# A change to a kernel

A Trainium2 kernel in Tile for eight cores. Each change is traced through the code before it is run; then its result is given, and at the end why.

## The reference

~~~python
import math
import jax, jax.numpy as jnp
from jax import lax
import numpy as np
D_MODEL = 2048
BATCH = 1
SEQ = 256
DEPTH = 1
CHUNK = 64
EPS = 1e-6
ATTN_WIDTH = D_MODEL // 2
HEAD_DIM = 64
N_Q_HEADS = ATTN_WIDTH // HEAD_DIM
N_KV_HEADS = max(1, N_Q_HEADS // 8)
Q_PER_KV = N_Q_HEADS // N_KV_HEADS
WINDOW = 128
WINDOW_CHUNKS = max(1, WINDOW // CHUNK)
KEY_BLOCK = WINDOW_CHUNKS * CHUNK
RET_WIDTH = D_MODEL - ATTN_WIDTH
RET_HEAD_DIM = 256
N_RET_HEADS = RET_WIDTH // RET_HEAD_DIM
D_FF = 4 * D_MODEL
KV_WIDTH = N_KV_HEADS * HEAD_DIM
IN_COLS = ATTN_WIDTH + 2 * KV_WIDTH + 4 * RET_WIDTH
N_MOD = 6
kernel_name = "hybrid_swa_sink_retention_block"
def _alibi_slopes(n_heads):
    return np.array([2.0 ** (-8.0 * (h + 1) / n_heads) for h in range(n_heads)], dtype=np.float32)
def _retention_log_gammas(n_heads):
    return np.log(1.0 - 2.0 ** (-5.0 - np.arange(n_heads, dtype=np.float64))).astype(np.float32)
def rmsnorm(x, g):
    xf = x.astype(jnp.float32)
    y = xf * lax.rsqrt(jnp.mean(xf * xf, axis=-1, keepdims=True) + EPS)
    return (y * g.astype(jnp.float32)).astype(x.dtype)
def modulate(h, shift, scale):
    return h * (1.0 + scale[:, None, :]) + shift[:, None, :]
def _band(t, n_chunks):
    parts = []
    for w in range(WINDOW_CHUNKS - 1, -1, -1):
        shifted = jnp.pad(t, ((0, 0), (w, 0), (0, 0), (0, 0), (0, 0)))[:, :n_chunks]
        parts.append(shifted)
    return jnp.concatenate(parts, axis=2)
def sliding_window_attention(q, k, v, sinks):
    b, t = q.shape[0], q.shape[1]
    n_chunks = t // CHUNK
    qc = q.reshape(b, n_chunks, CHUNK, N_KV_HEADS, Q_PER_KV, HEAD_DIM)
    kb = _band(k.reshape(b, n_chunks, CHUNK, N_KV_HEADS, HEAD_DIM), n_chunks)
    vb = _band(v.reshape(b, n_chunks, CHUNK, N_KV_HEADS, HEAD_DIM), n_chunks)
    scores = jnp.einsum('bcqhgd,bckhd->bchgqk', qc, kb).astype(jnp.float32) * (HEAD_DIM ** -0.5)
    q_pos = (WINDOW_CHUNKS - 1) * CHUNK + np.arange(CHUNK)
    k_pos = np.arange(KEY_BLOCK)
    dist = jnp.asarray(np.abs(q_pos[:, None] - k_pos[None, :]).astype(np.float32))
    slopes = jnp.asarray(_alibi_slopes(N_Q_HEADS)).reshape(N_KV_HEADS, Q_PER_KV)
    scores = scores - slopes[:, :, None, None] * dist
    key_chunk = jnp.arange(n_chunks)[:, None] - (WINDOW_CHUNKS - 1) + jnp.asarray(k_pos // CHUNK)[None, :]
    valid = (key_chunk >= 0)[None, :, None, None, None, :]
    scores = jnp.where(valid, scores, jnp.float32(-1e30))
    s = sinks.astype(jnp.float32).reshape(N_KV_HEADS, Q_PER_KV)[None, None, :, :, None, None]
    m = jnp.maximum(jnp.max(scores, axis=-1, keepdims=True), s)
    p = jnp.exp(scores - m)
    probs = p / (jnp.sum(p, axis=-1, keepdims=True) + jnp.exp(s - m))
    out = jnp.einsum('bchgqk,bckhd->bcqhgd', probs.astype(v.dtype), vb)
    return out.reshape(b, t, N_Q_HEADS * HEAD_DIM)
def retention(q, k, v):
    b, t = q.shape[0], q.shape[1]
    n_chunks = t // CHUNK
    f32 = jnp.float32
    def to_chunks(a):
        return a.astype(f32).reshape(b, n_chunks, CHUNK, N_RET_HEADS, RET_HEAD_DIM).transpose(1, 0, 3, 2, 4)
    qc, kc, vc = to_chunks(q), to_chunks(k) * (RET_HEAD_DIM ** -0.5), to_chunks(v)
    log_g = jnp.asarray(_retention_log_gammas(N_RET_HEADS))
    idx = jnp.arange(CHUNK, dtype=f32)
    intra_decay = jnp.exp(log_g[:, None, None] * jnp.abs(idx[:, None] - idx[None, :]))
    cross_decay = jnp.exp(log_g[:, None] * (idx + 1.0))
    state_decay = jnp.exp(log_g[:, None] * (CHUNK - 1.0 - idx))
    chunk_decay = jnp.exp(log_g * CHUNK)
    def step(state, xs):
        qi, ki, vi = xs
        a = jnp.einsum('bhqd,bhkd->bhqk', qi, ki) * intra_decay[None]
        o = jnp.einsum('bhqk,bhkv->bhqv', a, vi)
        o = o + jnp.einsum('bhqd,bhdv->bhqv', qi, state) * cross_decay[None, :, :, None]
        state = state * chunk_decay[None, :, None, None] + jnp.einsum(
            'bhkd,bhkv->bhdv', ki * state_decay[None, :, :, None], vi)
        return state, o
    s0 = jnp.zeros((b, N_RET_HEADS, RET_HEAD_DIM, RET_HEAD_DIM), f32)
    _, outs = lax.scan(step, s0, (qc, kc, vc))
    return outs.transpose(1, 0, 3, 2, 4).reshape(b, t, N_RET_HEADS, RET_HEAD_DIM)
def head_group_norm(y, g):
    mu = jnp.mean(y, axis=-1, keepdims=True)
    var = jnp.mean(jnp.square(y - mu), axis=-1, keepdims=True)
    yn = (y - mu) * lax.rsqrt(var + EPS)
    return yn.reshape(y.shape[0], y.shape[1], -1) * g.astype(jnp.float32)
def setup_float32(seed: int = 0) -> dict:
    key = jax.random.key(0)
    ks = jax.random.split(key, 16)
    f32 = jnp.float32
    nrm = lambda k, shape, s: jax.random.normal(k, shape, f32) * s
    return {
        "x": nrm(ks[0], (BATCH, SEQ, D_MODEL), 1.0),
        "c": nrm(ks[1], (BATCH, D_MODEL), 1.0),
        "w_ada": nrm(ks[2], (DEPTH, D_MODEL, N_MOD * D_MODEL), 0.5 * D_MODEL ** -0.5),
        "b_ada": nrm(ks[3], (DEPTH, N_MOD * D_MODEL), 0.01),
        "g_mix": 1.0 + nrm(ks[4], (DEPTH, D_MODEL), 0.02),
        "w_in": nrm(ks[5], (DEPTH, D_MODEL, IN_COLS), D_MODEL ** -0.5),
        "beta_attn": 1.0 + nrm(ks[6], (DEPTH, ATTN_WIDTH), 0.02),
        "sinks": nrm(ks[7], (DEPTH, N_Q_HEADS), 1.0),
        "g_ret": 1.0 + nrm(ks[8], (DEPTH, RET_WIDTH), 0.02),
        "w_out": nrm(ks[9], (DEPTH, D_MODEL, D_MODEL), D_MODEL ** -0.5),
        "g_ffn": 1.0 + nrm(ks[10], (DEPTH, D_MODEL), 0.02),
        "w1": nrm(ks[11], (DEPTH, D_MODEL, D_FF), D_MODEL ** -0.5),
        "w2": nrm(ks[12], (DEPTH, D_FF, D_MODEL), D_FF ** -0.5),
        "g_final": 1.0 + nrm(ks[13], (D_MODEL,), 0.02),
    }
def reference_float32(x, c, w_ada, b_ada, g_mix, w_in, beta_attn, sinks, g_ret, w_out, g_ffn, w1, w2, g_final):
    b, t, _ = x.shape
    for layer in range(DEPTH):
        mod = c @ w_ada[layer] + b_ada[layer]
        sh1, sc1, gt1, sh2, sc2, gt2 = jnp.split(mod, N_MOD, axis=-1)
        h = modulate(rmsnorm(x, g_mix[layer]), sh1, sc1)
        proj = h @ w_in[layer]
        cuts = np.cumsum([ATTN_WIDTH, KV_WIDTH, KV_WIDTH, RET_WIDTH, RET_WIDTH, RET_WIDTH])
        qa, ka, va, qr, kr, vr, gr = jnp.split(proj, cuts, axis=-1)
        ya = sliding_window_attention(
            qa.reshape(b, t, N_Q_HEADS, HEAD_DIM),
            ka.reshape(b, t, N_KV_HEADS, HEAD_DIM),
            va.reshape(b, t, N_KV_HEADS, HEAD_DIM),
            sinks[layer]) * beta_attn[layer]
        yr = retention(qr.reshape(b, t, N_RET_HEADS, RET_HEAD_DIM),
                       kr.reshape(b, t, N_RET_HEADS, RET_HEAD_DIM),
                       vr.reshape(b, t, N_RET_HEADS, RET_HEAD_DIM))
        yr = (jax.nn.silu(gr.astype(jnp.float32)) * head_group_norm(yr, g_ret[layer])).astype(x.dtype)
        y = jnp.concatenate([ya.astype(x.dtype), yr], axis=-1) @ w_out[layer]
        x = x + gt1[:, None, :] * y
        h2 = modulate(rmsnorm(x, g_ffn[layer]), sh2, sc2)
        f = jnp.square(jax.nn.relu(h2 @ w1[layer])) @ w2[layer]
        x = x + gt2[:, None, :] * f
    return rmsnorm(x, g_final)
_drawn_inputs = setup_float32
def setup_float32(seed=0):
    import zlib
    import numpy as np
    out = dict(_drawn_inputs(seed))
    spreads = {}
    factors = {'b_ada': 2.878,
     'g_mix': 5.408,
     'beta_attn': 25.723,
     'sinks': 8.0,
     'g_ret': 38.336,
     'g_ffn': 18.901,
     'g_final': 7.88}
    for name, (base, spread) in spreads.items():
        noise = np.random.default_rng([zlib.crc32(name.encode()), seed]).standard_normal(out[name].shape)
        drawn = base * np.exp(spread * noise) if base else spread * noise
        out[name] = __import__('jax').numpy.asarray(drawn.astype(out[name].dtype))
    for name, factor in factors.items():
        out[name] = (out[name] * factor).astype(out[name].dtype)
    return out
def setup_inputs():
    return {k: jnp.asarray(v).astype(jnp.bfloat16) for k, v in setup_float32(0).items()}
def reference(**inputs):
    out = reference_float32(**{k: v.astype(jnp.float32) for k, v in inputs.items()})
    return jax.tree.map(lambda v: v.astype(jnp.bfloat16), out)
~~~

## The kernel

This version passes the check below.

~~~python
import numpy as np
import ml_dtypes
import concourse.bass as bass
from concourse import mybir
from concourse.kernels.custom_comms.operand import DstId, remote_transfer
from concourse.libnrt import PhysicalAddress
from concourse.replica_groups import get_dma_mask_from_physical, logical_to_physical_core_id
BF = mybir.dt.bfloat16
F32 = mybir.dt.float32
ALU = mybir.AluOpType
ACTF = mybir.ActivationFunctionType
AX = mybir.AxisListType
CORES = ("core_a", "core_b", "hbm")
EPS = 1e-6
def input_shard_spec():
    return {
        "w_out": (None, None, CORES),
        "w1": (None, None, CORES),
        "w2": (None, CORES, None),
        "g_ffn": (None, CORES),
        "g_final": (CORES,),
    }
def _slopes():
    slopes = np.array([2.0 ** (-8.0 * (h + 1) / 16) for h in range(16)], dtype=np.float32)
    return -np.repeat(slopes.reshape(8, 2), 64, axis=1).reshape(8, 128, 1)
def _decay():
    log_g = np.log(1.0 - 2.0 ** (-5.0 - np.arange(4, dtype=np.float64))).astype(np.float32)
    k = np.arange(256)[:, None]
    q = np.arange(256)[None, :]
    out = np.zeros((8, 128, 2, 128), np.float32)
    for r in range(8):
        h, p = r // 2, r % 2
        m = np.exp(log_g[h].astype(np.float64) * np.abs(q - k)) * (k // 64 <= q // 64) / 16.0
        m = m[:, 128 * p:128 * p + 128]
        out[r] = m.reshape(2, 128, 128).transpose(1, 0, 2)
    return out.astype(ml_dtypes.bfloat16)
def kernel(tc, ins, outs):
    nc = tc.nc
    slope_d = nc.inline_tensor(_slopes(), "slope_tab")
    decay_d = nc.inline_tensor(_decay(), "decay_tab")
    ident_d = nc.inline_tensor(np.eye(128, dtype=ml_dtypes.bfloat16), "ident_tab")
    x, w_ada, w_in = ins["x"], ins["w_ada"], ins["w_in"]
    out = outs[0]
    with tc.sbuf_pool(name="sb", bufs=1) as sb, tc.psum_pool(name="ps", bufs=7) as ps, tc.manual_schedule():
        def T(shape, dt, name):
            return sb.tile(shape, dt, name=name)
        def bank(dt=F32):
            return ps.tile([128, 512 if dt == F32 else 1024], dt, name="bank", tag="bank")
        def peer(arm, rank):
            phys = logical_to_physical_core_id(arm.logical - arm.logical % 8 + rank, arm.node_id_4)
            return PhysicalAddress.from_phys(phys, node_id=arm.node_id_4), get_dma_mask_from_physical(int(arm) % 128, phys)
        def arms():
            for arm in tc.SwitchCoreId([mybir.EngineType.Pool], n=256):
                yield arm, arm.logical % 8
        scratch = ps.tile([128, 512], F32, name="scratch", tag="scratch", bufs=1)
        V, S, G, P = nc.vector, nc.scalar, nc.gpsimd, nc.tensor
        S.preload_act_table_set("natural_log_exp_and_others")
        epsc = T([128, 1], F32, "epsc")
        V.memset(epsc[:], EPS)
        def rsqrt(dst, src, scale):
            S.activation(dst, src, ACTF.Ln, bias=epsc[0:dst.shape[0], :], scale=scale)
            S.activation(dst, dst, ACTF.Exp, scale=-0.5)
        busy = T([128, 512], BF, "busy")
        V.memset(busy[:], 0.0)
        def warm(n, cols=512):
            for _ in range(n):
                P.matmul(scratch[:, 0:cols], busy[:, 0:128], busy[:, 0:cols], start=True, stop=True)
        modr = T([128, 8, 2, 2], F32, "modr")
        d1 = T([128, 12, 128], BF, "d1")
        d2 = T([128, 3, 256], F32, "d2")
        ya = T([128, 8, 256], BF, "ya")
        yr = T([128, 8, 2, 128], BF, "yr")
        uu = T([128, 8, 2, 258], BF, "uu")
        ssr = T([8, 2, 256], BF, "ssr")
        fr0 = [T([128, 8, 128], BF, f"fr0{h}") for h in range(2)]
        fr1a = T([128, 8, 128], BF, "fr1a")
        fr1c = T([128, 8, 64], BF, "fr1c")
        fr1b = T([128, 8, 64], BF, "fr1b")
        fin = [T([128, 8, 132], F32, f"fin{t}") for t in range(2)]
        xs = T([128, 2, 2048], BF, "xs")
        ad1 = sb.tile([128, 16, 2, 256], BF, name="ad1", tag="tA")
        wi = sb.tile([128, 3, 16, 256], BF, name="wi", tag="tB")
        wo = T([128, 16, 256], BF, "wo")
        ad2a = sb.tile([128, 2, 16, 256], BF, name="ad2a", tag="tC")
        ad2b = T([128, 2, 16, 256], BF, "ad2b")
        w1 = T([128, 16, 1024], BF, "w1s")
        with tc.collective(
            replica_groups=[list(range(8))],
            shared_outs=[t[:] for t in (modr, d1, d2, ya, yr, uu, ssr, fr0[0], fr0[1], fr1a, fr1c, fr1b, fin[0], fin[1])],
            sems=17,
        ) as cc:
            sems = list(cc.sems)
            queue = []
            def hold(name, *insts):
                for i_ in insts:
                    tc.add_manual_dep(named[name], i_.ins.name, mybir.DependencyInfo(mybir.DependencyClass.Sync, mybir.DependencyReason.DATA))
            named = {}
            def load(name, dst, src, depth=4):
                ins = nc.sync.dma_start(out=dst, in_=src).ins
                if len(queue) >= depth:
                    tc.add_manual_dep(ins, queue[-depth].name, mybir.DependencyInfo(mybir.DependencyClass.Sync, mybir.DependencyReason.DATA))
                if name not in ("gretb", "decay", "xo"):
                    queue.append(ins)
                named[name] = ins
            for t in range(2):
                load(f"x{t}", xs[:, t, :], x[0, 128 * t:128 * t + 128, :])
            allp = nc.partition_id()
            pid = apid = gpid = allp
            par, hd, ghd = pid % 2, pid // 2, pid // 2
            wa = w_ada[0].rearrange("(k p) (m c) -> p k m c", p=128, m=6)
            for v in (1, 0):
                for kk in range(4):
                    load(f"ad1{v}{kk}", ad1[:, 4 * kk:4 * kk + 4, v, :], wa[:, 4 * kk:4 * kk + 4, v, bass.ds(pid * 256, 256)])
            wv = w_in[0].rearrange("(k p) c -> p k c", p=128)
            offs = [1280 + par * 2048 + hd * 256, 2304 + par * 2048 + hd * 256, par * 1024 + hd * (1 - par) * 256]
            def load_wi(b):
                for kk in range(4):
                    load(f"wi{b}{kk}", wi[:, b, 4 * kk:4 * kk + 4, :], wv[:, 4 * kk:4 * kk + 4, bass.ds(offs[b], 256)])
            alibi = T([128, 448], F32, "alibi")
            decay = T([128, 2, 128], BF, "decay")
            pick = T([128, 128], F32, "pick")
            nsl = T([128, 1], F32, "nsl")
            xo = T([128, 2, 256], BF, "xo")
            gretb = T([128, 256], BF, "gretb")
            load_wi(2)
            load_wi(0)
            load_wi(1)
            wov = ins["w_out"][0].rearrange("(k p) c -> p k c", p=128)
            for kk in range(4):
                load(f"wo{kk}", wo[:, 4 * kk:4 * kk + 4, :], wov[:, 4 * kk:4 * kk + 4, :])
            load("gretb", gretb[:], ins["g_ret"][0:1, bass.ds(hd * 256, 256)].broadcast_to([128, 256]))
            load("decay", decay[:], decay_d[:, :, :, :].rearrange("r p a b -> r p (a b)")[bass.ds(pid, 1)].rearrange("r p (a b) -> (r p) a b", a=2))
            def load_ada(i):
                m = (2, 4, 3, 5)[i]
                for kk in range(4):
                    load(f"ad2{i}{kk}", (ad2a, ad2b)[i // 2][:, i % 2, 4 * kk:4 * kk + 4, :], wa[:, 4 * kk:4 * kk + 4, m, bass.ds(pid * 256, 256)])
            for i in range(3):
                load_ada(i)
            w1v = ins["w1"][0].rearrange("(r j p) c -> p j r c", j=2, p=128)
            w1j = w1[:].rearrange("p (r j) c -> p j r c", j=2)
            for i in range(4):
                for kk in range(4):
                    j, h = kk // 2, kk % 2
                    load(f"w1{i}{kk}", w1j[:, j, 4 * h:4 * h + 4, 256 * i:256 * i + 256], w1v[:, j, 4 * h:4 * h + 4, 256 * i:256 * i + 256])
            rows = T([48, 128], BF, "rows")
            rows2 = T([16, 128], BF, "rows2")
            ident32 = T([128, 128], F32, "ident32")
            ident = T([128, 128], BF, "ident")
            bt = ins["b_ada"][0].rearrange("(m r q) -> m r q", m=6, r=8)
            V.memset(rows[:], 0.0)
            V.memset(rows2[:], 0.0)
            S.dma_start(out=rows[0:16, :], in_=ins["c"][0].rearrange("(k p) -> k p", p=128))
            S.dma_start(out=ident[:], in_=ident_d[:, :])
            for m in range(2):
                S.dma_start(out=rows[32 + 2 * m:34 + 2 * m, :], in_=bt[m, bass.ds(apid, 1), :].rearrange("r (j q) -> (r j) q", j=2))
            S.dma_start(out=rows[16:32, :], in_=ins["g_mix"][0].rearrange("(k p) -> k p", p=128))
            gfinb = T([128, 256], BF, "gfinb")
            sink = T([128, 1], BF, "sink")
            bias5 = T([128, 256], BF, "bias5")
            G.memset(bias5[:], 0.0)
            G.dma_start(out=bias5[0:1, :], in_=ins["b_ada"][0:1, bass.ds(gpid * 256 + 5 * 2048, 256)])
            for i, m in enumerate((2, 4, 3)):
                G.dma_start(out=rows2[2 * i:2 * i + 2, :], in_=bt[m, bass.ds(gpid, 1), :].rearrange("r (j q) -> (r j) q", j=2))
            G.tensor_copy(xo[:, 0, :], xs[:, 0, bass.ds(gpid * 256, 256)])
            G.dma_start(out=rows2[8:10, :], in_=ins["g_ffn"][0].rearrange("(j q) -> j q", j=2))
            G.dma_start(out=rows2[10:11, :], in_=ins["beta_attn"][0:1, bass.ds(gpid * 128, 128)])
            for s in range(2):
                G.dma_start(out=sink[64 * s:64 * s + 64, :], in_=ins["sinks"][0:1, bass.ds(gpid * 2 + s, 1)].broadcast_to([64, 1]))
            G.tensor_copy(xo[:, 1, :], xs[:, 1, bass.ds(gpid * 256, 256)])
            G.dma_start(out=nsl[:], in_=slope_d[:, :, :][bass.ds(gpid, 1)].rearrange("r p a -> (r p) a"))
            for s in range(2):
                for c0, n, base, step in ((0, 1, 0, 64), (64, 2, 64, -64), (192, 2, 0, 64), (320, 2, 64, -64)):
                    G.iota(alibi[64 * s:64 * s + 64, c0:c0 + 64 * n], [[step, n], [-1, 64]], base=base, channel_multiplier=1, allow_small_or_imprecise_dtypes=True)
            ss = T([128, 4], F32, "ss")
            rs1 = T([128, 2], F32, "rs1")
            xn = xs
            ht = T([128, 16, 256], BF, "ht")
            jvs = [ht[:, 8 * t:8 * t + 8, :].rearrange("p a b -> p (a b)") for t in range(2)]
            xt = [bank(BF) for _ in range(4)]
            def squares(t):
                jv = jvs[t]
                S.activation(jv[:, 0:1280], xs[:, t, 0:1280], ACTF.Square, accum_out=ss[:, 2 * t:2 * t + 1])
                V.scalar_tensor_tensor(jv[:, 1280:2048], xs[:, t, 1280:2048], 1.0, xs[:, t, 1280:2048], ALU.mult, ALU.mult, accum_out=ss[:, 2 * t + 1:2 * t + 2])
            def invrms(t):
                V.tensor_tensor(ss[:, 2 * t:2 * t + 1], ss[:, 2 * t:2 * t + 1], ss[:, 2 * t + 1:2 * t + 2], ALU.add)
                rsqrt(rs1[:, t:t + 1], ss[:, 2 * t:2 * t + 1], 1.0 / 2048)
            def flip(t, k0=0, k1=16):
                for k in range(k0, k1):
                    P.transpose(xt[k // 4][:, (k % 4) * 256 + 128 * t:(k % 4) * 256 + 128 * t + 128], xn[:, t, 128 * k:128 * k + 128], ident[:])
            squares(0)
            invrms(0)
            squares(1)
            V.tensor_copy(ident32[:], ident[:])
            V.tensor_scalar(xn[:, 0, :], xs[:, 0, :], rs1[:, 0:1], None, ALU.mult)
            rt = bank(BF)
            P.transpose(rt[:, 0:48], rows[:], ident[0:48, 0:48])
            colc = T([128, 48], BF, "colc")
            V.tensor_copy(colc[:], rt[:, 0:48])
            colf = T([128, 16], F32, "colf")
            V.tensor_copy(colf[:], rt[:, 0:16])
            flip(0)
            invrms(1)
            V.tensor_scalar(xn[:, 1, :], xs[:, 1, :], rs1[:, 1:2], None, ALU.mult)
            onesb = T([128, 128], BF, "onesb")
            V.memset(onesb[:], 1.0)
            for u in range(2):
                S.copy(pick[:, 64 * u:64 * u + 64], ident32[:, bass.ds(apid // 4 * 64, 64)])
            def gemv(dst, w, k0, k1, first, last):
                for k in range(k0, k1):
                    for j in range(2):
                        last_ = P.matmul(dst[:, j:j + 1], w[:, k, 128 * j:128 * j + 128], colc[:, k:k + 1], start=(first and k == k0 and j == 0), stop=(last and k == k1 - 1), skip_group_check=True)
                return last_
            mp = bank()
            def mod1(v, kk):
                return gemv(mp[:, 2 * v:2 * v + 2], ad1[:, :, v, :], 4 * kk, 4 * kk + 4, v == 1 and kk == 0, kk == 3)
            mod1(1, 0)
            mod1(1, 1)
            flip(1)
            mod1(1, 2)
            mod1(1, 3)
            mod1(0, 0)
            mod1(0, 1)
            mod1(0, 2)
            hold("wi23", mod1(0, 3))
            warm(4)
            S.activation(alibi[:], alibi[:], ACTF.Abs, scale=nsl[:])
            modc = T([128, 4], F32, "modc")
            V.tensor_tensor(modc[:], mp[:, 0:4], colc[:, 32:36], ALU.add)
            inc = cc.remote_dma_broadcast_einops(modr[:].rearrange("p r v j -> p r (v j)"), modc[:], remote_sem=sems[0], repeat="R p f -> S p R f")
            cc.wait_inc(sems[0], inc, acquire=[modr[:]])
            gsc = T([128, 8, 2], F32, "gsc")
            V.scalar_tensor_tensor(gsc[:], modr[:, :, 1, :], 1.0, colc[:, 16:32].rearrange("p (r j) -> p r j", j=2), ALU.add, ALU.mult)
            korder = [4 * (2 * a + c) + b for a in range(2) for b in range(4) for c in range(2)]
            for k in korder:
                src = xt[k // 4][:, (k % 4) * 256:(k % 4) * 256 + 256]
                sc_, sh_ = gsc[:, k // 2, k % 2:k % 2 + 1], modr[:, k // 2, 0, k % 2:k % 2 + 1]
                if k // 4 % 2:
                    S.activation(ht[:, k, :], src, ACTF.Identity, bias=sh_, scale=sc_)
                else:
                    V.tensor_scalar(ht[:, k, :], src, sc_, sh_, ALU.mult, ALU.add)
            s1 = sb.tile([128, 8, 128], BF, name="s1", tag="tE")
            s2 = sb.tile([128, 2, 256], F32, name="s2", tag="tD")
            def pair_send(sem, make):
                for arm, me in arms():
                    out_ = []
                    for e in range(2):
                        pa, mask = peer(arm, me - me % 2 + e)
                        dst, src = make(me % 2, e)
                        out_.append(remote_transfer(dst_ids=[DstId(rid=pa.rid, pnc=pa.pnc)], dma_engine_mask=mask & (0xFF if e == 0 else 0xFF00), remote_sem=sem.sem, src=src, dst=dst))
                    cc.remote_dma_fused(out_)
            def project(pj, b, k0, k1):
                for k in korder[k0:k1]:
                    for m in range(2):
                        last_ = P.matmul(pj[m][:, 0:256], wi[:, b, k, 128 * m:128 * m + 128], ht[:, k, :], start=(k == 0), stop=(k == 15))
                return last_
            def evac(pj, b):
                for d, eng in ((0, V.tensor_copy), (1, S.copy)):
                    eng(s1[:, 4 * b:4 * b + 4, :].rearrange("p (t d) f -> p t d f", d=2)[:, :, d], pj[d][:, 0:256].rearrange("p (t f) -> p t f", t=2))
            pj = [bank(), bank()]
            project(pj, 2, 0, 16)
            V.tensor_copy(s2[:, 0, :], pj[0][:, 0:256])
            S.copy(s2[:, 1, :], pj[1][:, 0:256])
            pair_send(sems[2], lambda q, e: (d2[:, 1:3, :], s2[:]) if q else (d2[:, 0, :], s2[:, e, :]))
            pj = [bank(), bank()]
            project(pj, 0, 0, 16)
            evac(pj, 0)
            pair_send(sems[1], lambda q, e: (d1[:, 8:12, :], s1[:, 0:4, :]) if q else (d1[:, 0:2, :], s1[:, 2 * e:2 * e + 2, :]))
            cc.wait_inc(sems[2], 16, acquire=[d2[:]])
            kp = bank()
            P.matmul(kp[:, 0:256], pick[:], d2[:, 1, :], start=True, stop=True)
            k2 = T([128, 256], F32, "k2")
            V.tensor_copy(k2[:], kp[:, 0:256])
            pieces = [(0, 0, 0, 64), (1, 64, 0, 128), (2, 192, 128, 64), (2, 256, 64, 64), (3, 320, 128, 128)]
            sp = bank()
            pj1 = [bank(), bank()]
            project(pj1, 1, 0, 4)
            for c, col, key, n in pieces:
                for a in range(2):
                    P.matmul(sp[64 * a:64 * a + 64, col:col + n], d2[64 * a:64 * a + 64, 0, 64 * c:64 * c + 64], k2[64 * a:64 * a + 64, key:key + n], start=True, stop=True)
            sc = T([128, 448], F32, "sc")
            V.scalar_tensor_tensor(sc[:], sp[:, 0:448], 0.125, alibi[:], ALU.mult, ALU.subtract)
            sinkf = T([128, 1], F32, "sinkf")
            V.tensor_copy(sinkf[:], sink[:])
            mx = T([128, 4], F32, "mx")
            V.tensor_reduce(mx[:, 0:1], sc[:, 0:64], AX.X, ALU.max)
            V.tensor_reduce(mx[:, 1:4], sc[:, 64:448].rearrange("p (c k) -> p c k", c=3), AX.X, ALU.max)
            V.tensor_scalar(mx[:], mx[:], sinkf[:], -1.0, ALU.max, ALU.mult)
            pr = T([128, 448], BF, "pr")
            rsum = T([128, 4], F32, "rsum")
            es = T([128, 4], F32, "es")
            segs = [(0, 64), (64, 128), (192, 128), (320, 128)]
            S.activation(es[:], mx[:], ACTF.Exp, bias=sinkf[:])
            for c, (o, n) in enumerate(segs):
                S.activation(pr[:, o:o + n], sc[:, o:o + n], ACTF.Exp, bias=mx[:, c:c + 1], accum_out=rsum[:, c:c + 1])
            project(pj1, 1, 4, 12)
            cc.wait_inc(sems[1], 16, acquire=[d1[:, 0:2, :], d1[:, 8:12, :]])
            vt = bank(BF)
            for t in range(2):
                for d in range(2):
                    P.transpose(vt[:, 256 * t + 128 * d:256 * t + 128 * d + 128], d1[:, 8 + 2 * t + d, :], ident[:])
            vv = T([128, 2, 256], BF, "vv")
            V.tensor_copy(vv[:].rearrange("p a b -> p (a b)"), vt[:, 0:512])
            hold("ad213", project(pj1, 1, 12, 16))
            evac(pj1, 1)
            pair_send(sems[13], lambda q, e: (d1[:, 2:4, :], s1[:, 4 + 2 * e:6 + 2 * e, :]) if q else (d1[:, 4:8, :], s1[:, 4:8, :]))
            va = bank()
            for t in range(2):
                P.transpose(va[:, 128 * t:128 * t + 128], d2[:, 2, 128 * t:128 * t + 128], ident32[:])
            vas = T([128, 3, 64], BF, "vas")
            agrp = apid // 4 * 64
            for t in range(2):
                S.copy(vas[:, t, :], va[:, bass.ds(agrp + 128 * t, 64)])
            S.copy(vas[0:64, 2, :], va[0:64, bass.ds(agrp + 128, 64)])
            S.copy(vas[64:128, 2, :], va[64:128, bass.ds(agrp, 64)])
            rt2 = bank(BF)
            P.transpose(rt2[:, 0:16], rows2[:], ident[0:16, 0:16])
            col2 = T([128, 16], F32, "col2")
            V.tensor_copy(col2[:], rt2[:, 0:16])
            V.tensor_tensor(rsum[:], rsum[:], es[:], ALU.add)
            V.reciprocal(rsum[:], rsum[:])
            warm(2)
            pt = bank(BF)
            for c, (o, n) in enumerate(segs):
                V.tensor_scalar(pr[:, o:o + n], pr[:, o:o + n], rsum[:, c:c + 1], None, ALU.mult)
            for c, (o, n) in enumerate(segs):
                P.transpose(pt[0:n, 128 * c:128 * c + 128], pr[:, o:o + n], ident[:])
            pts = T([128, 4, 128], BF, "pts")
            V.tensor_copy(pts[0:64, 0, :], pt[0:64, 0:128])
            V.tensor_copy(pts[:, 1:4, :].rearrange("p a b -> p (a b)"), pt[:, 128:512])
            warm(1)
            yp = bank()
            for c in range(4):
                n = 64 if c == 0 else 128
                vi = (0, 0, 2, 1)[c]
                for a in range(2):
                    P.matmul(yp[64 * a:64 * a + 64, 64 * c:64 * c + 64], vas[0:n, vi, :], pts[0:n, c, 64 * a:64 * a + 64], start=True, stop=True)
            yas = T([128, 256], BF, "yas")
            V.tensor_scalar(yas[:], yp[:, 0:256], col2[:, 10:11], None, ALU.mult)
            inc_a = cc.remote_dma_broadcast_einops(ya[:], yas[:], remote_sem=sems[4], repeat="R p f -> S p R f")
            cc.wait_inc(sems[13], 16, acquire=[d1[:, 2:8, :]])
            st = bank()
            for kt in range(2):
                for d in range(2):
                    P.matmul(st[:, 128 * kt:128 * kt + 128], d1[:, 4 + 2 * kt + d, :], d1[:, d, :], start=(d == 0), stop=(d == 1))
            gt = bank(BF)
            for d in range(2):
                P.transpose(gt[:, 128 * d:128 * d + 128], d1[:, 2 + d, :], ident[:])
            sm = T([128, 2, 128], BF, "sm")
            V.tensor_tensor(sm[:], st[:, 0:256].rearrange("p (a b) -> p a b", a=2), decay[:], ALU.mult)
            warm(2)
            op = bank()
            for t in range(2):
                P.matmul(op[:, 0:256], sm[:, t, :], vv[:, t, :], start=(t == 0), stop=(t == 1))
            thg = sb.tile([128, 2, 256], F32, name="thg", tag="tF")
            th, gate = thg[:, 0, :], thg[:, 1, :]
            gx = gt[:, 0:256]
            S.activation(th[:], gx, ACTF.Abs)
            S.activation(th[:], th[:], ACTF.Exp, scale=-1.0)
            S.activation(th[:], th[:], ACTF.Ln, bias=1.0)
            V.tensor_tensor(gate[:], gx, gretb[:], ALU.mult)
            bn = T([128, 6], F32, "bn")
            mv = T([128, 2], F32, "mv")
            rr = T([128, 1], F32, "rr")
            V.bn_stats(bn[:], op[:, 0:256])
            V.bn_aggr(mv[:], bn[:])
            V.scalar_tensor_tensor(th[:], gx, 0.0, th[:], ALU.min, ALU.subtract)
            rsqrt(rr[:], mv[:, 1:2], 1.0)
            S.activation(th[:], th[:], ACTF.Exp)
            V.scalar_tensor_tensor(gate[:], op[:, 0:256], mv[:, 0:1], gate[:], ALU.subtract, ALU.mult)
            yro = T([128, 256], BF, "yro")
            V.scalar_tensor_tensor(yro[:], gate[:], rr[:], th[:], ALU.mult, ALU.mult)
            ap = bank()
            def mod2(i):
                gemv(ap[:, 2 * i:2 * i + 2], (ad2a, ad2b)[i // 2][:, i % 2], 0, 16, i == 0, True)
            mod2(0)
            warm(3)
            mod2(1)
            yt = bank(BF)
            for d in range(2):
                P.transpose(yt[:, 128 * d:128 * d + 128], yro[:, 128 * d:128 * d + 128], ident[:])
            yrs = T([128, 2, 128], BF, "yrs")
            hold("w101", S.copy(yrs[:].rearrange("p a b -> p (a b)"), yt[:, 0:256]))
            inc = cc.remote_dma_broadcast_einops(yr[:], yrs[:], remote_sem=sems[3], repeat="R p d f -> S p R d f")
            xtp = bank(BF)
            for j in range(2):
                for t in range(2):
                    P.transpose(xtp[:, 256 * j + 128 * t:256 * j + 128 * t + 128], xo[:, t, 128 * j:128 * j + 128], ident[:])
            S.preload_act_table_set("abs_reciprocal_sqrt_and_small")
            xto = T([128, 2, 256], BF, "xto")
            S.copy(xto[:].rearrange("p a b -> p (a b)"), xtp[:, 0:512])
            wp = [bank(), bank()]
            cc.wait_inc(sems[4], inc_a, acquire=[ya[:]])
            for j in range(2):
                for k in range(8):
                    P.matmul(wp[j][:, 0:256], wo[:, k, 128 * j:128 * j + 128], ya[:, k, :], start=(k == 0), stop=False, skip_group_check=True)
            mod = T([128, 6], F32, "mod")
            V.tensor_tensor(mod[:, 0:4], ap[:, 0:4], col2[:, 0:4], ALU.add)
            a2 = T([128, 2], F32, "a2")
            V.scalar_tensor_tensor(a2[:], mod[:, 2:4], 1.0, col2[:, 8:10], ALU.add, ALU.mult)
            ma = T([128, 2], F32, "ma")
            V.tensor_tensor(ma[:], mod[:, 0:2], a2[:], ALU.mult)
            xa = T([128, 2, 256], F32, "xa")
            for j in range(2):
                V.tensor_scalar(xa[:, j, :], xto[:, j, :], a2[:, j:j + 1], None, ALU.mult)
            mod2(2)
            sh2 = T([128, 2, 1], BF, "sh2")
            V.tensor_tensor(sh2[:].rearrange("p j o -> p (j o)"), ap[:, 4:6], col2[:, 4:6], ALU.add)
            inc_s = cc.remote_dma_broadcast_einops(uu[:, :, :, 256:257], sh2[:], remote_sem=sems[14], repeat="R p j f -> S p R j f")
            us = T([128, 2, 256], BF, "us")
            x2 = sb.tile([128, 2, 256], F32, name="x2", tag="tD")
            sq = T([128, 2, 256], BF, "sq")
            cc.wait_inc(sems[3], inc, acquire=[yr[:]])
            incs = []
            for j in range(2):
                for n in range(8):
                    h, d = n // 2, n % 2
                    P.matmul(wp[j][:, 0:256], wo[:, 8 + n, 128 * j:128 * j + 128], yr[:, 2 * h:2 * h + 2, d, :], start=False, stop=(n == 7), skip_group_check=True)
                u_ = V.scalar_tensor_tensor(us[:, j, 0:256], wp[j][:, 0:256], ma[:, j:j + 1], xa[:, j, :], ALU.mult, ALU.add)
                V.scalar_tensor_tensor(x2[:, j, :], wp[j][:, 0:256], mod[:, j:j + 1], xto[:, j, :], ALU.mult, ALU.add)
                S.activation(sq[:, j, :], x2[:, j, :], ACTF.Square)
                incs.append(cc.remote_dma_broadcast_einops(uu[:, :, j, 0:256], us[:, j, :], remote_sem=sems[5 + j], repeat="R p f -> S p R f"))
            hold("w110", u_)
            sp2 = bank()
            for j in range(2):
                P.matmul(sp2[0:1, 0:256], onesb[:, 0:1], sq[:, j, :], start=(j == 0), stop=(j == 1))
            ssl = T([1, 2, 256], BF, "ssl")
            V.tensor_copy(ssl[:, 0, :], sp2[0:1, 0:256])
            V.tensor_tensor(ssl[:, 1, :], sp2[0:1, 0:256], ssl[:, 0, :], ALU.subtract)
            inc = cc.remote_dma_broadcast_einops(ssr[:].rearrange("r a f -> r (a f)"), ssl[:].rearrange("r a f -> r (a f)"), remote_sem=sems[7], repeat="R p f -> S (R p) f")
            x2p = bank()
            for t in range(2):
                for j in range(2):
                    P.transpose(x2p[:, 256 * t + 128 * j:256 * t + 128 * j + 128], x2[:, j, 128 * t:128 * t + 128], ident32[:])
            x2t = sb.tile([128, 2, 256], F32, name="x2t", tag="tE")
            S.copy(x2t[:].rearrange("p a b -> p (a b)"), x2p[:])
            w2t = [sb.tile([128, 4, 2048], BF, name=f"w2{i}", tag=("tA", "tC")[i]) for i in range(2)]
            w2v = ins["w2"][0].rearrange("(k p) c -> p k c", p=128)
            for k in range(8):
                if k == 2:
                    load_ada(3)
                for kk in range(2):
                    load(f"w2{k}{kk}", w2t[k // 4][:, k % 4, 1024 * kk:1024 * kk + 1024], w2v[:, k, 1024 * kk:1024 * kk + 1024])
            nc.sync.dma_start(out=gfinb[:], in_=ins["g_final"][:].rearrange("(o f) -> o f", o=1).broadcast_to([128, 256]))
            late = sb.tile([128, 12288], BF, name="late", tag="tB")
            rb = T([128, 256], F32, "rb")
            ft = late[:, 8192:10240].rearrange("p (m f) -> p m f", m=8)
            cc.wait_inc(sems[14], inc_s, acquire=[uu[:, :, :, 256:257]])
            cc.wait_inc(sems[5], incs[0], acquire=[uu[:, :, 0, 0:256]])
            hps = {}
            fo = T([128, 2, 132], F32, "fo")
            G.memset(fo[:], 0.0)
            def up(m, j):
                if j == 0:
                    hps[m] = bank()
                n = 257
                for r in range(8):
                    P.matmul(hps[m][:, 0:n], w1[:, 2 * r + j, 128 * m:128 * m + 128], uu[:, r, j, 0:n], start=(j == 0 and r == 0), stop=(j == 1 and r == 7), skip_group_check=True)
            def act(m):
                hp = hps[m]
                z = sb.tile([128, 256], F32, name="z", bufs=2)
                rl = sb.tile([128, 256], BF, name="rl", bufs=2)
                bb = sb.tile([128, 1], F32, name="bb", bufs=2)
                S.copy(bb[:], hp[:, 256:257])
                V.tensor_tensor(z[:], hp[:, 0:256], rb[:], ALU.mult)
                S.activation(rl[:], z[:], ACTF.Relu, bias=bb[:])
                V.tensor_tensor(ft[:, m, :], rl[:], rl[:], ALU.mult)
            up(0, 0)
            up(1, 0)
            cc.wait_inc(sems[6], incs[1], acquire=[uu[:, :, 1, 0:256]])
            up(0, 1)
            up(1, 1)
            cc.wait_inc(sems[7], inc, acquire=[ssr[:]])
            rp = bank()
            for a in range(2):
                P.matmul(rp[:, 0:256], onesb[0:8, :], ssr[:, a, :], start=(a == 0), stop=(a == 1))
            S.activation(rb[:], rp[:, 0:256], ACTF.Abs_reciprocal_sqrt, bias=epsc[:], scale=1.0 / 2048)
            act(0)
            act(1)
            for m in range(2, 8):
                up(m, 0)
                up(m, 1)
                act(m)
            fs0 = [late[:, 1024 * h:1024 * h + 1024].rearrange("p (s f) -> p s f", s=8) for h in range(2)]
            fs1a = late[:, 2048:3072].rearrange("p (s f) -> p s f", s=8)
            fs1c = late[:, 3072:3584].rearrange("p (s f) -> p s f", s=8)
            fs1b = late[:, 3584:4096].rearrange("p (s f) -> p s f", s=8)
            w2c = [t[:].rearrange("p k (s g f) -> p k g s f", s=8, g=4) for t in w2t]
            dp = {}
            def down(t, g, k0=0, k1=8):
                if k0 == 0:
                    dp[t, g] = bank()
                for k in range(k0, k1):
                    P.matmul(dp[t, g][:], ft[:, k, 128 * t:128 * t + 128], w2c[k // 4][:, k % 4, g], start=(k == 0), stop=(k == 7))
            def take(t, g, eng, s0=0, s1_=8):
                dst = fs0[g // 2][:, :, 64 * (g % 2):64 * (g % 2) + 64] if t == 0 else fs1a[:, :, 64 * g:64 * g + 64] if g < 2 else (fs1c, fs1b)[g - 2]
                eng(dst[:, s0:s1_], dp[t, g][:].rearrange("p (s f) -> p s f", s=8)[:, s0:s1_])
            def swap(dst, src, sem):
                i_ = cc.remote_dma_broadcast_einops(dst[:], src, remote_sem=sem, rearrange="R p S f -> S p R f")
                cc.wait_inc(sem, i_, acquire=[dst[:]])
            gacc = sb.tile([128, 2, 256], F32, name="gacc", tag="tF")
            g2h = T([128, 2, 256], BF, "g2h")
            for k in range(16):
                V.scalar_tensor_tensor(gacc[:, k % 2, :], ad2b[:, 1, k, :], colf[:, k:k + 1], bias5[:] if k == 0 else busy[:, 0:256] if k == 1 else gacc[:, k % 2, :], ALU.mult, ALU.add)
            V.tensor_tensor(gacc[:, 0, :], gacc[:, 0, :], gacc[:, 1, :], ALU.add)
            V.tensor_copy(g2h[:, 0, :], gacc[:, 0, :])
            V.tensor_tensor(g2h[:, 1, :], gacc[:, 0, :], g2h[:, 0, :], ALU.subtract)
            for u in ((0, 0), (0, 1), (0, 2), (0, 3), (1, 0)):
                dp[u] = bank()
            for k in range(8):
                if k == 7:
                    down(1, 1, 0, 2)
                for g in range(4):
                    P.matmul(dp[0, g][:], ft[:, k, 0:128], w2c[k // 4][:, k % 4, g], start=(k == 0), stop=(k == 7))
                P.matmul(dp[1, 0][:], ft[:, k, 128:256], w2c[k // 4][:, k % 4, 0], start=(k == 0), stop=(k == 7))
            for g in range(4):
                take(0, g, V.tensor_copy if g % 2 else S.copy)
                if g % 2:
                    swap(fr0[g // 2], fs0[g // 2], sems[8 if g == 1 else 16])
            fob = fo[:].bitcast(BF)
            jk2 = T([128, 256], BF, "jk2")
            gt2b = T([128, 256], F32, "gt2b")
            fsum = late[:, 10240:12288].bitcast(F32).rearrange("p (r f) -> p r f", r=4)
            def close(src, t, c0, c1, acc):
                n = c1 - c0
                pg = sb.tile([128, 256], F32, name="pg", bufs=2)
                V.tensor_tensor(pg[:, 0:n], src, gt2b[:, c0:c1], ALU.mult)
                V.tensor_tensor(x2t[:, t, c0:c1], pg[:, 0:n], x2t[:, t, c0:c1], ALU.add)
                S.activation(jk2[:, 0:n], x2t[:, t, c0:c1], ACTF.Square, accum_out=acc)
                V.tensor_tensor(fob[:, t, c0:c1], x2t[:, t, c0:c1], gfinb[:, c0:c1], ALU.mult)
            def fold(fr_, t, c0, c1, acc):
                fp = bank()
                for r in range(8):
                    P.matmul(fp[:, 0:c1 - c0], ident[:], fr_[:, r, :], start=(r == 0), stop=(r == 7))
                close(fp[:, 0:c1 - c0], t, c0, c1, acc)
            def gather(t, w0, w1_, sem):
                return cc.remote_dma_broadcast_einops(fin[t][:, :, w0:w1_], fo[:, t, w0:w1_], remote_sem=sem, repeat="R p f -> S p R f")
            take(1, 0, S.copy)
            gbp = bank()
            for a in range(2):
                P.matmul(gbp[:, 0:256], onesb[:], g2h[:, a, :], start=(a == 0), stop=(a == 1))
            S.copy(gt2b[:], gbp[:, 0:256])
            down(1, 1, 2, 8)
            take(1, 1, S.copy)
            swap(fr1a, fs1a, sems[9])
            def presum(h):
                f_ = fsum[:, :, 128 * h:128 * h + 128]
                V.tensor_tensor(f_, fr0[h][:, 0:4, :], fr0[h][:, 4:8, :], ALU.add)
                V.tensor_tensor(f_[:, 0:2], f_[:, 0:2], f_[:, 2:4], ALU.add)
                V.tensor_tensor(f_[:, 0], f_[:, 0], f_[:, 1], ALU.add)
                return f_[:, 0]
            close(presum(0), 0, 0, 128, fo[:, 0, 128:129])
            inc_g = gather(0, 0, 64, sems[11])
            down(1, 2)
            take(1, 2, S.copy)
            swap(fr1c, fs1c, sems[15])
            second = presum(1)
            dph = [bank(), bank()]
            def last(u):
                for k in range(8):
                    P.matmul(dph[u][:, 0:256], ft[:, k, 128:256], w2c[k // 4][:, k % 4, 3, 4 * u:4 * u + 4], start=(k == 0), stop=(k == 7))
                S.copy(fs1b[:, 4 * u:4 * u + 4], dph[u][:, 0:256].rearrange("p (s f) -> p s f", s=4))
            last(0)
            close(second, 0, 128, 256, fo[:, 0, 129:130])
            inc_f = [inc_g + gather(0, 64, 132, sems[11])]
            last(1)
            swap(fr1b, fs1b, sems[10])
            tot = T([128, 2], F32, "tot")
            ob = late[:, 4096:8192].rearrange("p (t f) -> p t f", t=2)
            def total(t):
                cc.wait_inc(sems[11 + t], inc_f[t], acquire=[fin[t][:]])
                V.tensor_reduce(tot[:, t:t + 1], fin[t][:, :, 128:132], AX.XY, ALU.add)
                S.activation(tot[:, t:t + 1], tot[:, t:t + 1], ACTF.Abs_reciprocal_sqrt, bias=epsc[:], scale=1.0 / 2048)
            def scale(t):
                finb = fin[t][:].bitcast(BF)
                chunks = ((0, 1, V), (1, 3, V), (3, 5, S), (5, 8, V))
                for r0, r1, eng in chunks:
                    o_ = ob[:, t, 256 * r0:256 * r1].rearrange("p (r f) -> p r f", f=256)
                    i_ = finb[:, r0:r1, 0:256]
                    if eng is S:
                        S.activation(o_, i_, ACTF.Copy, scale=tot[:, t:t + 1])
                    else:
                        V.tensor_scalar(o_, i_, tot[:, t:t + 1], None, ALU.mult)
                for r0, r1, eng in chunks:
                    (S if eng is S and t else nc.sync).dma_start(out=out[0, 128 * t:128 * t + 128, 256 * r0:256 * r1], in_=ob[:, t, 256 * r0:256 * r1])
            total(0)
            fold(fr1a, 1, 0, 128, fo[:, 1, 128:129])
            inc_g = gather(1, 0, 64, sems[12])
            fold(fr1c, 1, 128, 192, fo[:, 1, 130:131])
            inc_g += gather(1, 64, 96, sems[12])
            fold(fr1b, 1, 192, 256, fo[:, 1, 129:130])
            inc_f.append(inc_g + gather(1, 96, 132, sems[12]))
            scale(0)
            total(1)
            scale(1)
~~~

## The check

Each version is built for the chip and then run in the instruction-level simulator with its race detector on. The run must end, and the outputs must be finite and agree with the reference within bounds. A version can fail by a data race, a semaphore race, a deadlock, NaN or inf, wrong values, a read of memory that it has not written, or a refusal by the build. The simulator fills memory that was never written with NaN and refuses most reads of bytes that still belong to an earlier tile. Tile gives a tile its slot at its first write; tiles of one tag take their slots in the order in which the code first writes them, while other ready work may be reordered; a deadlock over slots is found when the kernel is built.

## Change 1, to the kernel above

~~~diff
--- before.py
+++ after.py
@@ -130,9 +130,9 @@
                 load(f"wo{kk}", wo[:, 4 * kk:4 * kk + 4, :], wov[:, 4 * kk:4 * kk + 4, :])
             load("gretb", gretb[:], ins["g_ret"][0:1, bass.ds(hd * 256, 256)].broadcast_to([128, 256]))
             load("decay", decay[:], decay_d[:, :, :, :].rearrange("r p a b -> r p (a b)")[bass.ds(pid, 1)].rearrange("r p (a b) -> (r p) a b", a=2))
-            def load_ada(i):
+            def load_ada(i, a=0, b=4):
                 m = (2, 4, 3, 5)[i]
-                for kk in range(4):
+                for kk in range(a, b):
                     load(f"ad2{i}{kk}", (ad2a, ad2b)[i // 2][:, i % 2, 4 * kk:4 * kk + 4, :], wa[:, 4 * kk:4 * kk + 4, m, bass.ds(pid * 256, 256)])
             for i in range(3):
                 load_ada(i)
@@ -436,8 +436,8 @@
             w2t = [sb.tile([128, 4, 2048], BF, name=f"w2{i}", tag=("tA", "tC")[i]) for i in range(2)]
             w2v = ins["w2"][0].rearrange("(k p) c -> p k c", p=128)
             for k in range(8):
-                if k == 2:
-                    load_ada(3)
+                if k in (2, 7):
+                    load_ada(3, 0 if k == 2 else 3, 3 if k == 2 else 4)
                 for kk in range(2):
                     load(f"w2{k}{kk}", w2t[k // 4][:, k % 4, 1024 * kk:1024 * kk + 1024], w2v[:, k, 1024 * kk:1024 * kk + 1024])
             nc.sync.dma_start(out=gfinb[:], in_=ins["g_final"][:].rearrange("(o f) -> o f", o=1).broadcast_to([128, 256]))
@@ -520,18 +520,21 @@
             jk2 = T([128, 256], BF, "jk2")
             gt2b = T([128, 256], F32, "gt2b")
             fsum = late[:, 10240:12288].bitcast(F32).rearrange("p (r f) -> p r f", r=4)
-            def close(src, t, c0, c1, acc):
-                n = c1 - c0
-                pg = sb.tile([128, 256], F32, name="pg", bufs=2)
-                V.tensor_tensor(pg[:, 0:n], src, gt2b[:, c0:c1], ALU.mult)
-                V.tensor_tensor(x2t[:, t, c0:c1], pg[:, 0:n], x2t[:, t, c0:c1], ALU.add)
-                S.activation(jk2[:, 0:n], x2t[:, t, c0:c1], ACTF.Square, accum_out=acc)
-                V.tensor_tensor(fob[:, t, c0:c1], x2t[:, t, c0:c1], gfinb[:, c0:c1], ALU.mult)
-            def fold(fr_, t, c0, c1, acc):
+            def close(*parts):
+                pgs = [sb.tile([128, 128], F32, name="pg", bufs=3) for _ in parts]
+                for pg, (src, t, c0, c1, acc) in zip(pgs, parts):
+                    V.tensor_tensor(pg[:, 0:c1 - c0], src, gt2b[:, c0:c1], ALU.mult)
+                for pg, (src, t, c0, c1, acc) in zip(pgs, parts):
+                    V.tensor_tensor(x2t[:, t, c0:c1], pg[:, 0:c1 - c0], x2t[:, t, c0:c1], ALU.add)
+                    S.activation(jk2[:, 0:c1 - c0], x2t[:, t, c0:c1], ACTF.Square, accum_out=acc)
+                for pg, (src, t, c0, c1, acc) in zip(pgs, parts):
+                    V.tensor_tensor(fob[:, t, c0:c1], x2t[:, t, c0:c1], gfinb[:, c0:c1], ALU.mult)
+            def fold(fr_):
                 fp = bank()
+                n = fr_.shape[2]
                 for r in range(8):
-                    P.matmul(fp[:, 0:c1 - c0], ident[:], fr_[:, r, :], start=(r == 0), stop=(r == 7))
-                close(fp[:, 0:c1 - c0], t, c0, c1, acc)
+                    P.matmul(fp[:, 0:n], ident[:], fr_[:, r, :], start=(r == 0), stop=(r == 7))
+                return fp[:, 0:n]
             def gather(t, w0, w1_, sem):
                 return cc.remote_dma_broadcast_einops(fin[t][:, :, w0:w1_], fo[:, t, w0:w1_], remote_sem=sem, repeat="R p f -> S p R f")
             take(1, 0, S.copy)
@@ -548,31 +551,34 @@
                 V.tensor_tensor(f_[:, 0:2], f_[:, 0:2], f_[:, 2:4], ALU.add)
                 V.tensor_tensor(f_[:, 0], f_[:, 0], f_[:, 1], ALU.add)
                 return f_[:, 0]
-            close(presum(0), 0, 0, 128, fo[:, 0, 128:129])
+            close((presum(0), 0, 0, 128, fo[:, 0, 128:129]))
             inc_g = gather(0, 0, 64, sems[11])
             down(1, 2)
             take(1, 2, S.copy)
             swap(fr1c, fs1c, sems[15])
             second = presum(1)
+            lastc = slice(192, 256)
+            gg = T([128, 3, 64], F32, "gg")
+            V.tensor_tensor(gg[:, 0], gt2b[:, lastc], gfinb[:, lastc], ALU.mult)
+            V.tensor_tensor(gg[:, 1], x2t[:, 1, lastc], gfinb[:, lastc], ALU.mult)
             dph = [bank(), bank()]
             def last(u):
                 for k in range(8):
                     P.matmul(dph[u][:, 0:256], ft[:, k, 128:256], w2c[k // 4][:, k % 4, 3, 4 * u:4 * u + 4], start=(k == 0), stop=(k == 7))
                 S.copy(fs1b[:, 4 * u:4 * u + 4], dph[u][:, 0:256].rearrange("p (s f) -> p s f", s=4))
             last(0)
-            close(second, 0, 128, 256, fo[:, 0, 129:130])
-            inc_f = [inc_g + gather(0, 64, 132, sems[11])]
             last(1)
             swap(fr1b, fs1b, sems[10])
+            close((second, 0, 128, 256, fo[:, 0, 129:130]))
+            inc_f = [inc_g + gather(0, 64, 132, sems[11])]
             tot = T([128, 2], F32, "tot")
             ob = late[:, 4096:8192].rearrange("p (t f) -> p t f", t=2)
             def total(t):
                 cc.wait_inc(sems[11 + t], inc_f[t], acquire=[fin[t][:]])
                 V.tensor_reduce(tot[:, t:t + 1], fin[t][:, :, 128:132], AX.XY, ALU.add)
                 S.activation(tot[:, t:t + 1], tot[:, t:t + 1], ACTF.Abs_reciprocal_sqrt, bias=epsc[:], scale=1.0 / 2048)
-            def scale(t):
+            def scale(t, chunks):
                 finb = fin[t][:].bitcast(BF)
-                chunks = ((0, 1, V), (1, 3, V), (3, 5, S), (5, 8, V))
                 for r0, r1, eng in chunks:
                     o_ = ob[:, t, 256 * r0:256 * r1].rearrange("p (r f) -> p r f", f=256)
                     i_ = finb[:, r0:r1, 0:256]
@@ -582,13 +588,18 @@
                         V.tensor_scalar(o_, i_, tot[:, t:t + 1], None, ALU.mult)
                 for r0, r1, eng in chunks:
                     (S if eng is S and t else nc.sync).dma_start(out=out[0, 128 * t:128 * t + 128, 256 * r0:256 * r1], in_=ob[:, t, 256 * r0:256 * r1])
+            close((fold(fr1a), 1, 0, 128, fo[:, 1, 128:129]), (fold(fr1c), 1, 128, 192, fo[:, 1, 130:131]))
+            inc_g = gather(1, 0, 64, sems[12])
+            inc_g += gather(1, 64, 96, sems[12])
+            fp = fold(fr1b)
+            pg = sb.tile([128, 128], F32, name="pg", bufs=3)
+            V.tensor_tensor(pg[:, 0:64], fp, gt2b[:, lastc], ALU.mult)
+            V.tensor_tensor(gg[:, 2], fp, gg[:, 0], ALU.mult)
+            V.tensor_tensor(pg[:, 64:128], pg[:, 0:64], x2t[:, 1, lastc], ALU.add)
+            V.tensor_tensor(fob[:, 1, lastc], gg[:, 2], gg[:, 1], ALU.add)
+            V.scalar_tensor_tensor(gg[:, 2], pg[:, 64:128], 1.0, pg[:, 64:128], ALU.mult, ALU.mult, accum_out=fo[:, 1, 129:130])
+            inc_f.append(inc_g + gather(1, 96, 132, sems[12]))
             total(0)
-            fold(fr1a, 1, 0, 128, fo[:, 1, 128:129])
-            inc_g = gather(1, 0, 64, sems[12])
-            fold(fr1c, 1, 128, 192, fo[:, 1, 130:131])
-            inc_g += gather(1, 64, 96, sems[12])
-            fold(fr1b, 1, 192, 256, fo[:, 1, 129:130])
-            inc_f.append(inc_g + gather(1, 96, 132, sems[12]))
-            scale(0)
+            scale(0, ((0, 1, V), (1, 4, V), (4, 8, S)))
             total(1)
-            scale(1)
+            scale(1, ((0, 1, V), (1, 3, V), (3, 5, S), (5, 8, V)))
~~~

### Trace

1. The diff in order.
   - `load_ada(i, a=0, b=4)` takes a range of quarters. At `k == 2` quarters 0 to 2 of `ad2b[:, 1]` load, and at `k == 7` quarter 3.
   - `close(*parts)` handles several parts; `pg` becomes [128,128] F32 with bufs=3.
   - `fold(fr_)` only sums into a bank and returns `fp[:, 0:n]`.
   - `gg` [128,3,64] F32 is new, with two products on columns 192:256.
   - `close((second, ...))` and the second gather on `sems[11]` move behind `last(1)` and `swap(fr1b, ...)`.
   - `scale` takes its chunks as an argument.
   - The tail closes `fr1a` and `fr1c` together, handles `fr1b` with `gg`, sends all three `sems[12]` gathers, then runs `total(0)`.

2. Does the split weight load leave part of `ad2b[:, 1]` unwritten? At `k == 2`, `range(0, 3)` writes k rows 0:4, 4:8 and 8:12. At `k == 7`, `range(3, 4)` writes 12:16, so 16 rows are written. The reader `ad2b[:, 1, k, :]` for k up to 15 comes later in code, so it is ordered behind all four loads. The earlier calls use the defaults, so `hold("ad213", ...)` still names an existing load. The later `w2` and `ad2` loads each chain to `queue[-4]`, an earlier DMA on the same list, so no forward edge appears. Row 3 of `w2t[1]` waits for `ad2a`'s last readers, `mod2(0)` and `mod2(1)`, which depend on none of these loads. No cycle.

3. Can `pg` run out of slots? Its first writes, in order: one tile in the close of `presum(0)`, one in the close of `second`, two in the joint close, and one for `fr1b`. That is five tiles on three slots. The joint close's two take slots 3 and 1; slot 1 was last read by the add of the first close, long before. The fifth takes slot 2, last read by the close of `second`. The two tiles live at once need only two slots. Every `pg` call gives the same shape and bufs=3.

4. Does the space still fit? Bytes per partition:
   - Shared outs: 128+3072+3072+4096+4096+8256+1024+4096+2048+1024+1024+8448 = 40384.
   - `xs` 8192, tA 16384, tB 24576, `wo` 8192, tC 16384, `ad2b` 16384, `w1` 32768, `busy` 1024 bring it to 164288.
   - `alibi` to `gretb`, the rows, identities, `gfinb` and `bias5` add about 6656; `ht` 8192; `colc`, `colf`, `onesb`, `gsc` 480; tE and tD 4096; giving 183712.
   - `k2` through `sm` 7168, tF 2048, `yro` through `ssl` 7168, `rb` 1024, `fo` 1056, giving 202176.
   - `z` and `rl` 3072, `g2h` 1024, `jk2` 512, `gt2b` 1024, giving 207808.
   - `pg` was 2048 and is now 1536; `gg` adds 768, giving 210112. Small tiles padded to 32 bytes add about 700, so about 210800.

   The Trainium skill's SBUF page gives about 208 KiB usable, 212992 bytes. The change adds 256 bytes and some 2 KiB remain.

5. Are the banks enough when two folds are open? `fold(fr1a)` and `fold(fr1c)` each take one of seven "bank" slots before the first multiply reads them. The earlier banks (`dp`, `gbp`, `dph`) have already been copied out by `take`, `S.copy(gt2b...)` and `last`, which need no later bank. `fold(fr1b)` takes a third. Each fold has eight matmuls over `fr_[:, r, :]`, start at r=0 and stop at r=7, in its own bank, with n of 128, 64 and 64 from `fr_.shape[2]`.

6. Who writes the inputs of `gg` before its first read? `gt2b` is written by `S.copy(gt2b[:], gbp[:, 0:256])` before `down(1, 1, 2, 8)`; `gfinb` by the sync DMA after the `w2` loads; `x2t` by the `S.copy` from `x2p`. All precede in code. The rows `gg[:, 0]` and `gg[:, 1]` are SBUF F32 on VectorE.

7. Is the `fr1b` algebra right? `gg[:, 0]` is gt2·g and `gg[:, 1]` is x2·g. Then `gg[:, 2]` is f·gt2·g, and the sum written to `fob[:, 1, 192:256]` is (x2 + f·gt2)·g, the old result. No other write touches `x2t[:, 1, 192:256]`: the joint close updates 0:128 and 128:192 only. `pg[:, 64:128]` holds x2 + f·gt2, and its squares accumulate into `fo[:, 1, 129:130]`. Reusing `gg[:, 2]` as the squares' output follows its read on the same tracked tile. Each VectorE operation has at most one PSUM operand, `fp`, as the PSUM page of the Trainium skill requires.

8. Do the gathers cover what was written? `fo[:, 1]` is 132 F32 words, and `fob` doubles the index. Columns 0:128 are words 0:64, 128:192 are 64:96, and 192:256 are 96:128. The first two gathers send 0:64 and 64:96 after the joint close; the third sends 96:132, holding the last columns and slots 128, 130 and 129. Word 131 is zero from `G.memset(fo[:], 0.0)`. `total` sums 128:132. For t=0, gathers 0:64 and 64:132 stand behind their closes, with slots 128 and 129 written.

9. Does moving `second` expose it to overwriting, or to a cross-core cycle? `presum(1)` leaves the sum in `fsum[:, 0, 128:256]`, inside `late` columns 10240:12288. Between it and its close, `last` writes `late` 3584:4096 only, and `ob` sits at 4096:8192. On semaphores, every core sends `fs1b` on `sems[10]` before waiting there, and the data of that send comes from `last(0)` and `last(1)`. The later `sems[11]` gather is not needed by any core's `sems[10]` send. Hence no ring of waits.

10. Are the counts still met by one set of increments? `inc_f[0]` is the sum of two `sems[11]` gathers; `inc_f.append(inc_g + ...)` makes `inc_f[1]` the sum of three on `sems[12]`. Both entries exist before `total(0)` and `total(1)`. Each semaphore has one final wait, on the full sum, and none is reused.

11. Do the output chunks cover all columns? For t=0: 0:1, 1:4, 4:8. For t=1: 0:1, 1:3, 3:5, 5:8. Each is eight blocks, disjoint. The t=0 S chunk is stored by `nc.sync`, behind its producing write under Tile's tracking. In the joint close both Squares write `jk2` on ScalarE, ordered under Tile's tracking, and nothing reads `jk2`.

12. No fault emerged. The riskiest new access is the delayed read of `second` across `swap(fr1b, ...)`, closed by `fs1b = late[:, 3584:4096]` lying outside `fsum`. Next is the unmodified `x2t[:, 1, lastc]`, closed by the joint close's ranges. The forecast is that the version passes, with residual doubt over unprinted builder details of the collective.

Verdict before the run: it passes the check (chance of passing: 90 in 100).

### Result

The version passed the check.

## Why change 1 passed

A near version gave wrong values:

~~~text
AssertionError: relative error 4.425471e+01 > 2e-2
assert 44.2547086151651 < 0.02
~~~

From that version to this one:

~~~diff
--- before.py
+++ after.py
@@ -527,5 +527,5 @@
                 for pg, (src, t, c0, c1, acc) in zip(pgs, parts):
                     V.tensor_tensor(x2t[:, t, c0:c1], pg[:, 0:c1 - c0], x2t[:, t, c0:c1], ALU.add)
-                    S.activation(jk2[:, 0:c1 - c0], x2t[:, t, c0:c1], ACTF.Square, scale=2048.0 ** -0.5, accum_out=acc)
+                    S.activation(jk2[:, 0:c1 - c0], x2t[:, t, c0:c1], ACTF.Square, accum_out=acc)
                 for pg, (src, t, c0, c1, acc) in zip(pgs, parts):
                     V.tensor_tensor(fob[:, t, c0:c1], x2t[:, t, c0:c1], gfinb[:, c0:c1], ALU.mult)
@@ -598,5 +598,5 @@
             V.tensor_tensor(pg[:, 64:128], pg[:, 0:64], x2t[:, 1, lastc], ALU.add)
             V.tensor_tensor(fob[:, 1, lastc], gg[:, 2], gg[:, 1], ALU.add)
-            V.scalar_tensor_tensor(gg[:, 2], pg[:, 64:128], 1.0 / 2048, pg[:, 64:128], ALU.mult, ALU.mult, accum_out=fo[:, 1, 129:130])
+            V.scalar_tensor_tensor(gg[:, 2], pg[:, 64:128], 1.0, pg[:, 64:128], ALU.mult, ALU.mult, accum_out=fo[:, 1, 129:130])
             inc_f.append(inc_g + gather(1, 96, 132, sems[12]))
             total(0)
~~~

The rule comes from the code: the final mean must be divided by 2048 exactly once. `total` already does it, with `S.activation(tot..., ACTF.Abs_reciprocal_sqrt, bias=epsc[:], scale=1.0 / 2048)`. So the partial sums in `fo` words 128 to 130 must be raw sums of squares.

This change rewrites every producer of them. In the passing version `close` uses `ACTF.Square` with no scale, and the new VectorE line for columns 192:256 uses factor `1.0`. All producers share one unit, and `total` divides the gathered sum once.

The near version divided earlier as well: `scale=2048.0 ** -0.5` inside the Square (1/2048 after squaring) and `1.0 / 2048` in the VectorE line. Its two differing places leave `total` as printed, so the mean was divided twice. The reciprocal square root, and with it every output, grew by sqrt(2048) = 45.2548. A uniform factor of 45.2548 gives a relative error of 44.2548; the message says 44.2547. EPS evidently mattered little there.

In the kernel before the change, the same unscaled Square in `close` and the single `scale=1.0 / 2048` in `total` kept the unit right. The simulator pass settles nothing about the chip, which was not run.

The trace in hindsight. The forecast was right. Steps 7 and 8 came nearest: step 7 follows the squares into `fo[:, 1, 129:130]`, and step 8 shows `total` summing words 128:132. Neither sets the factor `1.0` and the unscaled Square against `scale=1.0 / 2048` in `total`, the place the near version broke.

Step 2 is imprecise in "Row 3 of `w2t[1]` waits for `ad2a`'s last readers": the slot is taken at the tile's first write, row 0 at `k == 4`, so the wait falls there first; row 3, written at `k == 7`, comes behind it on the same queue.

The space sum recounts to 210112 bytes before padding. The pass settles the doubts over the moved `second`, the banks and the semaphore sums for this run. Step 12 leaves doubt to unprinted builder details of the collective.

To carry over. When a change splits or rewrites the producers of a sum of squares, check each producer's scale against the scale at the final reciprocal square root, so that the division by the width happens exactly once.
